# A change to a kernel

A Trainium2 kernel in raw Bass. Each change is traced through the code before it is run; then its result is given, and at the end why.

## The inputs

From the reference program:

~~~python
D_MODEL = 1024
BATCH = 1
SEQ = 256
DEPTH = 1
CONV_A_WIDTH = 512
CONV_A_K = 3
DN_HEADS = 8
DN_DK = 128
DN_DV = 128
DN_CONV_K = 5
CHUNK = 64
DN_QK = DN_HEADS * DN_DK
DN_VW = DN_HEADS * DN_DV
N_BRANCH = 2
D_FF = 2816
N_MOD = 9
EPS = 1e-6
SPLIT_SIZES = (
    CONV_A_WIDTH,
    CONV_A_WIDTH,
    CONV_A_WIDTH,
    2 * DN_QK + DN_VW,
    DN_VW,
    4 * DN_HEADS,
    N_BRANCH * D_MODEL,
)
IN_COLS = sum(SPLIT_SIZES)
SPLIT_OFFSETS = tuple(int(v) for v in np.cumsum(SPLIT_SIZES)[:-1])
DEPTH_2 = 2
N_META = 16
RMS_EPS = 1e-6
D_FF_2 = 4 * D_MODEL
N_EVEN = (DEPTH_2 + 1) // 2
N_ODD = DEPTH_2 // 2
RWKV_HEAD = 64
RWKV_WIDTH = D_MODEL // 2
RWKV_HEADS = RWKV_WIDTH // RWKV_HEAD
DECAY_RANK = 64
ICLR_RANK = 64
GATE_RANK = 128
GN_EPS = RWKV_HEAD * 1e-5
POOL_WIDTH = D_MODEL - RWKV_WIDTH
POOL_WINDOWS = (2, 4, 8, 16)
POOL_GROUPS = len(POOL_WINDOWS)
POOL_GROUP_W = POOL_WIDTH // POOL_GROUPS
EVEN_IN = SHIFT_WIDTH + POOL_WIDTH
DIFF_HEADS = 8
SUBLN_EPS = 1e-5
def setup_inputs(seed=0):
    out = dict(first_inputs(seed))
    for name, value in second_inputs(seed + 1).items():
        if name != "x":
            out[name + "_2"] = value
    return out
def setup_inputs(seed=0):
    import zlib
    import numpy as np
    out = dict(_drawn_inputs(seed))
    spreads = {}
    factors = {'norm_ffn1': 4.367,
     'dn_norm': 35.334,
     'norm_ffn2': 29.41,
     'ev_w_up_2': 2.985,
     'ev_a0_2': 3.246,
     'ev_k_k_2': 102.653,
     'ev_ln_b_2': 3.651,
     'norm_mix': 3.01}
    for name, (base, spread) in spreads.items():
        noise = np.random.default_rng([zlib.crc32(name.encode()), seed]).standard_normal(out[name].shape)
        drawn = base * np.exp(spread * noise) if base else spread * noise
        out[name] = __import__('jax').numpy.asarray(drawn.astype(out[name].dtype))
    for name, factor in factors.items():
        out[name] = (out[name] * factor).astype(out[name].dtype)
    return out
~~~

## The kernel

This version passes the check below. Parts that the changes do not touch are left out, as marked.

~~~python
from contextlib import ExitStack
import numpy as np
import concourse.bass as bass
from concourse import mybir
F32 = mybir.dt.float32
F32R = mybir.dt.float32r
ALU = mybir.AluOpType
ACT = mybir.ActivationFunctionType
AX = mybir.AxisListType
P = 128
D = 1024
DT = D // P
T1 = 256
META = 16
T2 = T1 + META
# ... lines 16 to 19 left out
HEADS = 8
SLAB_K = 8
SLAB_N = 256
RING = 4
LANDED = 16
# ... lines 25 to 48 left out
class Section:
    def __init__(self, name, pairs, kts, pick, rs=1, taker="dve", ada0=None, flat=False):
        self.name, self.pairs, self.kts, self.pick, self.rs = name, pairs, kts, pick, rs
        self.g = len(kts)
        self.ada0, self.flat = ada0, flat
        self.taker, self.r0, self.s0, self.o0, self.t0, self.other = taker, 0, 0, 0, 0, None
class Plan:
    def __init__(self):
        self.sections = []
        self.raw = []
        self.s = self.o = 0
        self.taken = {"act": 0, "dve": 0}
    def add(self, sec, between=()):
        sec.r0, sec.s0, sec.o0 = len(self.raw), self.s, self.o
        sec.t0 = self.taken[sec.taker]
# ... lines 64 to 80 left out
def by_cols(name, kts, layer=0, c0=0):
# ... lines 82 to 103 left out
    return pick
EV_ORDER = (6, 2, 3, 0, 1, 4, 5)
# ... lines 106 to 112 stand in the diff
ADA_IN_MIX = (UPFRONT + BESIDE_UP) // 2
ADA_LATE = UPFRONT + BESIDE_UP + BESIDE_CA
# ... lines 115 to 117 left out
def make_plan():
# ... lines 119 to 123 left out
    S = {}
    def add(name, pairs, pick, kts=K8, between=(), **kw):
        S[name] = plan.add(Section(name, pairs, kts, pick, **kw), between)
# ... lines 127 to 140 left out
    late = ADA_SLABS - ADA_LATE
# ... lines 142 to 159 left out
    for r, (sec, n, g) in enumerate(plan.raw):
# ... lines 161 to 180 left out
def rope():
# ... lines 182 to 184 left out
def constants():
# ... lines 186 to 198 left out
    place, cols, at0 = {}, [], 0
# ... lines 200 to 214 left out
def build(nc, t, plan, S, const_cols, place):
    with ExitStack() as ctx:
        def sb(name, shape, dt=F32, c=ctx):
            return c.enter_context(nc.sbuf_tensor(name, shape, dt))
# ... lines 219 to 236 left out
        raw = sb("raw", [P, RING, SLAB_K, SLAB_N])
        w_at = nc.sbuf_base
        w_hi = sb("w_hi", [P, 2, SLAB_K, SLAB_N], F32R)
        w_lo = sb("w_lo", [P, 2, SLAB_K, SLAB_N], F32R)
# ... lines 241 to 243 left out
        x_hi = sb("x_hi", [P, DT, T2], F32R)
        x_lo = sb("x_lo", [P, DT, T2], F32R)
# ... lines 246 to 256 left out
        stat = sb("stat", [P, 4, T2])
        root_junk = sb("root_junk", [P, 1])
        c_act = sb("c_act", [P, DT])
        banks = [ctx.enter_context(nc.psum_tensor(f"bank{i}", [P, 512], F32)) for i in range(8)]
        def const(name, rows=P):
            a, b = place[name]
            return cst[0:rows, a:b]
# ... lines 264 to 274 left out
        raw_used = sem("raw_used")
        hi_done = sem("hi_done")
        slab_done = sem("slab_done")
        act_took = sem("act_took")
        dve_took = sem("dve_took")
# ... lines 280 to 284 left out
        def link(eng, who, ins):
            steps[who] += 1
            ins.then_inc(step[who], 1)
            eng.wait_ge(step[who], steps[who])
# ... lines 289 to 358 left out
        def act_pairs(act, sec, take, peeled=1, ahead=False, whole=True):
# ... lines 360 to 371 left out
        def dve_pairs(dve, sec, take, between=None, ahead=False, whole=True):
# ... lines 373 to 386 left out
        def keep_busy(stationary, moving, times, bank=7):
            for _ in range(times):
                nc.tensor.matmul(banks[bank][:, 0:moving.shape[-1]], stationary, moving, start=True, stop=True)
        def pe_pairs(pe, sec, xh, xl, L, after=None, norm=None, tile_ready=None, U=2, busy=0, begun=(), by_tiles=False, busy_bank=7, lead=None):
# ... lines 391 to 433 left out
        KA = SLAB // ADA_N
        def dve_ada(dve, blk, b, half, r, r_at, landed, k0=0, k1=KA, odd=stat_odd):
# ... lines 436 to 469 left out
        norm_count, mid_count, lo_count, hi_count, add_count = [0], [0], [0], [0], [0]
        n_add = sem("n_add")
        n_sq, n_sum, n_ms, n_y, n_mid, n_hi, n_lo = (sem(x) for x in ("n_sq", "n_sum", "n_ms", "n_y", "n_mid", "n_hi", "n_lo"))
        def root_tables(act):
            nc.scalar.activation(root_junk[:], col("eps_row", 0), ACT.Abs_reciprocal_sqrt)
        def inverse_root(dve, act_wait, act_done, ms, y, tmp, out, ms_wait=None, between=None):
# ... lines 476 to 483 left out
        class Norm:
            def __init__(self, src, L, a_cols, b_cols=None, prep=None, dst=None, add_to=None, folded=False):
# ... lines 486 to 494 left out
            def square(self, act, u, sq):
                nc.scalar.activation(sq[:, 2 * u:2 * u + 2], self.src[:, 2 * u:2 * u + 2], ACT.Square).then_inc(n_sq, 1)
# ... lines 497 to 502 left out
                        nc.tensor.matmul(banks[6][:, 0:self.L], const("ones"), sq[:, k], start=k == 0, stop=False)
                pe.wait_ge(n_sq, 4 * self.q + u + 1)
                for k in (2 * u, 2 * u + 1):
                    mm = nc.tensor.matmul(banks[6][:, 0:self.L], const("ones"), sq[:, k], start=k == 0, stop=k == DT - 1)
# ... lines 507 to 516 left out
            def root_on_act(self, act, L=None):
                self.rooted_on_act, L = True, L or self.L
                sums = banks[6][:, 0:L]
                act.wait_ge(n_sum, self.q + 1)
                nc.scalar.activation(stat[:, 1, 0:L], sums, ACT.Abs_reciprocal_sqrt, bias=col("eps_row", 0), scale=1.0 / D).then_inc(n_y, 1)
                nc.scalar.activation(stat[:, 0, 0:L], sums, ACT.Identity, bias=col("eps_row", 0), scale=1.0 / D).then_inc(n_ms, 1)
            def root_on_dve(self, dve):
                self.rooted_on_dve, L = True, self.L
                inverse_root(dve, n_y, self.q + 1, stat[:, 0, 0:L], stat[:, 1, 0:L], stat[:, 2, 0:L], stat[:, 3, 0:L], n_ms)
            def on_act(self, act, mid=None, between=None, between_at=0):
# ... lines 527 to 537 left out
            def on_dve(self, dve, mid=None):
# ... lines 539 to 558 left out
            def wait_tile(self, eng, k):
                eng.wait_ge(n_lo, self.lo0 + k + 1)
            def wait_scaled(self, eng, k):
                eng.wait_ge(n_mid, self.mid0 + k + 1)
        class LateNorm(Norm):
            def __init__(self, src, L, a_cols):
                Norm.__init__(self, src, L, a_cols)
                self.add0 = add_count[0]
                add_count[0] += 3
            def on_act(self, act, mid=None, between=None):
                for k in range(DT):
                    nc.scalar.activation(x_of(self.L)[0][:, k, 0:self.L], self.src[:, k], ACT.Identity, bias=0.0, scale=self.a_cols(k)).then_inc(n_hi, 1)
            def on_dve(self, dve, mid=None):
                for k in range(DT):
                    dve.wait_ge(n_hi, self.hi0 + k + 1)
                    nc.vector.scalar_tensor_tensor(out=x_of(self.L)[1][:, k, 0:self.L], in0=self.src[:, k], scalar=self.a_cols(k),
                                                   in1=x_of(self.L)[0][:, k, 0:self.L].bitcast(F32), op0=ALU.mult, op1=ALU.subtract).then_inc(n_lo, 1)
# ... lines 576 to 578 left out
            def add_squares(self, dve, sq, n):
                half = (4, 2, 1)[n]
                if n:
                    dve.wait_ge(n_add, self.add0 + n)
                else:
                    dve.wait_ge(n_sq, 4 * self.q + 4)
                nc.vector.tensor_tensor(sq[:, 0:half], sq[:, 0:half], sq[:, half:2 * half], ALU.add).then_inc(n_add, 1)
            def one_total(self, pe, sq):
                pe.wait_ge(n_add, self.add0 + 3)
                nc.tensor.matmul(banks[6][:, 0:self.L], const("ones"), sq[:, 0], start=True, stop=True).then_inc(n_sum, 1)
            def squared_on_dve(self, dve, rr):
# ... lines 590 to 595 stand in the diff
                    out=scale_col[:], in0=mod[:, 8 * scale:8 * scale + 8], scalar=1.0, in1=col(w_name, 0, 8), op0=ALU.add, op1=ALU.mult))
            return (lambda k: scale_col[:, k:k + 1]), (lambda k: mod[:, 8 * shift + k:8 * shift + k + 1]), prep
        h1 = h[:, :, META:T2]
        norm_ffn1 = Norm(h1, T1, *modulation("norm_ffn1", 0, 1))
# ... lines 600 to 617 left out
        def opening_dve(dve):
            dve.wait_ge(vec_in, 16)
            dve.wait_ge(c_ready, 1)
            def slab(a):
                blk, half = a // 2, a % 2
                dve_ada(dve, blk, blk % 2, half, a, a, LANDED * (a // RING + 1), odd=odd0[0][:])
# ... lines 624 to 650 left out
        class Chain:
            def __init__(self, tag):
                self.p_zero, self.p_ready, self.p_done, self.yu_ready, self.y_half, self.y_mid, self.y_done, self.whole_zero, self.whole_diag, self.whole_done = (
                    sem(f"{x}_{tag}") for x in ("p_zero", "p_ready", "p_done", "yu_ready", "y_half", "y_mid", "y_done", "whole_zero", "whole_diag", "whole_done"))
                self.grown = {"p": 0, "y": 0, "yu": 0, "mid": 0, "diag": 0, "whole": 0, "zero": 0, "clear": 0, "half": 0}
        class Inverse:
            def __init__(self, a_t, x, y, prod, whole, nh, C, flip, on, p_banks=(0, 1), y_banks=(4, 5)):
# ... lines 658 to 810 left out
            def __init__(self, parts, store):
                self.pairs = [(sec, n) for sec, pairs in parts for n in pairs]
                self.store = store
                self.done = {"pe": 0, "act": 0, "dve": 0}
                self.t0 = self.pairs[0][0].t0
            def slab(self, p):
                sec, n = self.pairs[p]
                return sec, 0, numbers(sec, None, 0, n, 0)
# ... lines 819 to 865 left out
            def on_dve(self, dve, upto):
                for m in range(self.done["dve"], upto):
                    if m % 4 == 3 and m // 4 + 2 < len(self.pairs):
                        split_lo(dve, self.slab(m // 4 + 2))
                self.done["dve"] = upto
        def swiglu(ups, down, gate, norm, then, first=False):
# ... lines 872 to 888 left out
                    def _(sp):
                        if first:
                            opening_sp(sp)
                        load_to(sp, down.r0 + 12 + RING)
# ... lines 893 to 908 left out
                        def square(i, u, U):
                            taken(act, down, None, u, 0)
                            then.square(act, u, sq)
# ... lines 912 to 1021 left out
        half_done, half_took, spilled = sem("half_done"), sem("half_took"), sem("spilled")
# ... lines 1023 to 1037 left out
            def _(sp):
                sp.dma_start(w_ba[:], t["w_ba"]).then_inc(small, 16)
                sp.dma_start(heads_row[:], t["heads"]).then_inc(small, 16)
                load_to(sp, S["qkv"].r0 + 12 + RING)
# ... lines 1042 to 1232 left out
                nc.tensor.matmul(banks[6][:, 256:288], const("ones")[0:1], heads_row[:].rearrange("p a b c -> p (a b c)"),
                                 start=True, stop=True).then_inc(ba_sem, 1)
# ... lines 1235 to 1248 left out
                                mm = nc.tensor.matmul(banks[6][:, 32 + 16 * d + 8 * c:40 + 16 * d + 8 * c], const("ones"), g_log[:, c, d], start=True, stop=True)
# ... lines 1250 to 1256 left out
                                mm = nc.tensor.matmul(banks[7][:, at0:at0 + 1], k_sq[:, m % 2, j, c * P:(c + 1) * P], const("ones")[:, 0:1], start=True, stop=True)
# ... lines 1258 to 1293 left out
            def _(sp):
                load_to(sp, S["gates1"].r0 + 1 + RING)
# ... lines 1296 to 1420 left out
            def _(pool):
                pool.wait_ge(a_done, 4)
                inverse[0].clear(pool)
                inverse[0].on_pool(pool)
                pool.wait_ge(a_done, 8)
                inverse[1].clear(pool)
                inverse[1].on_pool(pool)
# ... lines 1428 to 1603 left out
            def _(sp):
                sp.wait_ge(spilled, 16 * 8)
                sp.dma_start(four(zt[:]), stored_tiles(0)).then_inc(z_in, 16)
                sp.dma_start(four(gate[:, 0:DT]), stored_tiles(4)).then_inc(gate_in, 16)
                load_to(sp, S["w_out"].r0 + 4 + RING)
            @block.scalar
            def _(act):
                def square(n):
                    if n >= 2:
                        act.wait_ge(on_sum, n - 1)
                    nc.scalar.activation(osq[:, 2 * (n % 2):2 * (n % 2) + 2], o_sum[:, 2 * n:2 * n + 2], ACT.Square)
                    nc.scalar.activation(qsq[:, 2 * (n % 2):2 * (n % 2) + 2], q_t[:, 2 * n:2 * n + 2], ACT.Square, scale=0.128).then_inc(on_sq, 1)
# ... lines 1616 to 1664 left out
                    nc.tensor.matmul(out, const("ones"), osq[:, 2 * (n % 2):2 * (n % 2) + 2], start=True, stop=False)
                    nc.tensor.matmul(out, const("ones"), qsq[:, 2 * (n % 2):2 * (n % 2) + 2], start=False, stop=True).then_inc(on_sum, 1)
# ... lines 1667 to 1739 left out
        def g_row(layer, k):
            return lambda ft: col("norm_g_2", (layer * 4 + k) * DT + ft)
        class BothNorms(Norm):
            def __init__(self, sq_both, sq_meta, n_sq2):
                Norm.__init__(self, h, T2, None, folded=True)
                add_count[0] += 2
                self.sq_both, self.sq_meta, self.n_sq2 = sq_both, sq_meta, n_sq2
# ... lines 1747 to 1757 left out
                        nc.tensor.matmul(banks[5][:, 0:META], const("ones"), self.sq_meta[:, k], start=k == 0, stop=k == DT - 1)
# ... lines 1759 to 1762 left out
                    nc.tensor.matmul(banks[6][:, 0:T1], const("ones"), sq[:, k], start=k == 0, stop=False)
                for k in (0, 1):
                    nc.tensor.matmul(banks[5][:, META:T2], const("ones"), self.sq_both[:, k], start=k == 0, stop=False)
                pe.wait_ge(n_sq, 4 * self.q + 4)
                for k in (6, 7):
                    mm = nc.tensor.matmul(banks[6][:, 0:T1], const("ones"), sq[:, k], start=False, stop=k == DT - 1)
# ... lines 1769 to 1771 left out
                    nc.tensor.matmul(banks[5][:, META:T2], const("ones"), self.sq_both[:, k], start=False, stop=k == DT - 1)
# ... lines 1773 to 1781 left out
            def on_act(self, act, mid, between):
                self.root_on_act(act, T1)
                between()
                act.wait_ge(q["ms2"], 1)
                nc.scalar.activation(stat[:, 1], stat[:, 0], ACT.Abs_reciprocal_sqrt, bias=col("eps_row", 0)).then_inc(q["y2"], 1)
                Norm.on_act(self, act, mid)
# ... lines 1788 to 1840 left out
        with nc.Block() as block:
            @block.sync
            def _(sp):
                sp.dma_start(w_up[:], t["ev_ups"][:, 0]).then_inc(q["ev_small"], 16)
                sp.dma_start(g_up[:], t["ev_ups"][:, 1]).then_inc(q["ev_small"], 16)
                load_to(sp, S["ev_u"].r0 + 2 + RING)
# ... lines 1847 to 1960 left out
            def _(pe):
# ... lines 1962 to 1979 left out
                def beside_u(i, n, U):
                    if n == 0:
                        pe.wait_ge(q["kk_ms"], 1)
                        pe.wait_ge(q["sh_done"], VAL2 + 1)
                        for c in range(3):
                            C = min(P, T2 - c * P)
# ... lines 1986 to 2037 left out
        with nc.Block() as block:
            @block.sync
            def _(sp):
                sp.dma_start(pool_wc[:], t["pool_w"]).then_inc(m["pw"], 16)
# ... lines 2042 to 2218 left out
            def _(act):
                def square(c):
                    C = min(P, T2 - c * P)
                    act.wait_ge(m["d2"], c + 1)
                    if c:
                        act.wait_ge(m["ms"], c)
                    nc.scalar.activation(dev2[0:C], dev[0:C, c], ACT.Square).then_inc(m["d2_sq"], 1)
                def root(c):
                    C = min(P, T2 - c * P)
# ... lines 2228 to 2233 left out
                def outputs(c):
                    C = min(P, T2 - c * P)
# ... lines 2236 to 2272 left out
            def _(dve):
# ... lines 2274 to 2331 left out
                def solved(c):
                    C = min(P, T2 - c * P)
                    dve.wait_ge(m["ww"], c + 1)
                    nc.vector.tensor_copy(w_r[0:C], banks[1][0:C]).then_inc(m["ww_out"], 1)
                def right_side(c):
                    C = min(P, T2 - c * P)
                    dve.wait_ge(m["rr"], c + 1)
                    nc.vector.tensor_copy(rhs_r[0:C], banks[0][0:C]).then_inc(m["rr_out"], 1)
                def centred(c):
                    C = min(P, T2 - c * P)
# ... lines 2342 to 2346 left out
                def variance(c):
                    C = min(P, T2 - c * P)
# ... lines 2349 to 2351 left out
                def normed(c):
                    C = min(P, T2 - c * P)
# ... lines 2354 to 2441 left out
        def plain(sec, xh, xl, dst, before=None, norm=None, then=None, L=T2, store=None, begun=()):
            late_then = isinstance(then, LateNorm)
            with ExitStack() as c, nc.Block() as block:
                uid[0] += 1
                tile = lambda name, n=L: sb(f"{name}{uid[0]}", [P, DT, n], c=c)
                mid = tile("mid", before.L if before else L) if before or norm else None
                sq = tile("sq") if norm else None
                @block.sync
                def _(sp):
                    load_to(sp, sec.r0 + sec.pairs * sec.g + RING)
                    if store:
                        store(sp, norm)
# ... lines 2454 to 2477 left out
                def _(dve):
                    if before:
                        before.on_dve(dve, mid)
                    dve_pairs(dve, sec, lambda i, u, U: norm.fold(dve, u, sq) if norm else None)
                    if norm:
                        norm.on_dve(dve, mid)
                @block.tensor
                def _(pe):
# ... lines 2486 to 2490 left out
                    if then and not late_then:
                        for u in range(4):
                            then.total(pe, u, sq)
        def mixer_out(sec, layer, tag, hs, L, xh=x_hi, xl=x_lo, begun=()):
            with ExitStack() as c:
                out = sb(f"mixed{tag}", [P, DT, L], c=c)
                norm, then = Norm(out, L, g_row(layer, 1), add_to=hs, folded=True), LateNorm(hs, L, g_row(layer, 2))
# ... lines 2498 to 2509 stand in the diff
                hid_lo = sb(f"mh_lo{layer}", [P, FF2T, pitch], F32R, c)[:, :, 0:L]
                relu = sb(f"relu{layer}", [P, 2, 2, L], c=c)
                sq = sb(f"relu2{layer}", [P, 2, 2, L], c=c)
                mid = over_x[:, 1, :, 0:L]
                s_sq, s_hi, s_lo = (sem(f"{x}{layer}") for x in ("mlp_sq", "mlp_hi", "mlp_lo"))
                with nc.Block() as block:
                    @block.sync
                    def _(sp):
                        load_to(sp, down.r0 + down.pairs * down.g + RING)
                        if store:
                            store(sp, norm)
                    @block.scalar
                    def _(act):
# ... lines 2523 to 2537 left out
                        act_pairs(act, up, take, ahead=True, whole=False)
                        split_hi_ahead(act, down)
                        take(None, up.pairs - 1, 1)
                        def square(i, u, U):
                            taken(act, down, None, u, 0)
# ... lines 2543 to 2549 stand in the diff
                    @block.vector
                    def _(dve):
                        dve.sem_inc(s_lo, 2)
                        before.on_dve(dve)
                        def low_part(i, u, U):
                            b, n = u % 2, at(i, U, u)
                            dve.wait_ge(s_hi, n + 1)
                            nc.vector.tensor_tensor(hid_lo[:, bass.ds(n * 2, 2)], sq[:, b], hid_hi[:, bass.ds(n * 2, 2)].bitcast(F32), ALU.subtract).then_inc(s_lo, 1)
                            if i is None and u == 14:
                                before.squared_on_dve(dve, rr[:])
                        def add_squares(i, u, U):
                            if i is None and u == 13:
                                before.add_squares(dve, squares, 0)
                            if i is None and u == 14:
                                before.add_squares(dve, squares, 1)
                                before.add_squares(dve, squares, 2)
# ... lines 2566 to 2568 left out
                        def scaled(i, u, U):
                            norm.fold(dve, u, squares)
                            outputs_ready(dve, down, None, u, 0)
                            for j in range(2):
# ... lines 2573 to 2579 stand in the diff
                            if i is None and u == 14:
                                before.one_total(pe, squares)
# ... lines 2582 to 2601 stand in the diff
        v_at = sb("v_at", [P, 3, HEADS, P], c=at_)
        by_sin = sb("by_sin", [P, 2, 2, T2], c=at_)
        turning = sb("turning", [P, P + 2 * T2], c=at_)
        rotate, cos_t, sin_t = turning[:, 0:P], turning[:, P:P + T2], turning[:, P + T2:P + 2 * T2]
        prob = sb("prob", [P, 2, 2, T2], c=at_)
# ... lines 2607 to 2612 stand in the diff
        lam_row = sb("lam_row", [1, 4, 64], c=at_)
# ... lines 2614 to 2620 stand in the diff
        names = ("sq", "sum", "ms", "y", "mid", "hi", "lo")
        b_ = {n: sem("b_" + n) for n in names}
        GROUPS, UNITS, STREAMED = 4, 2 * HEADS, 12
        units = [(head, qt) for head in range(HEADS) for qt in range(2)]
        woven = [S[f"od_{x}{g}"] for g in range(GROUPS) for x in "qkv"] + [S["od_out"]]
        slots = range(-4, UNITS + 6)
# ... lines 2627 to 2632 stand in the diff
        def score_banks(n):
            return (4, 5) if n > STREAMED and n % 2 else (2, 3)
# ... lines 2635 to 2638 left out
        def slab(p):
            return woven[p], 0, numbers(woven[p], None, 0, 0, 0)
        def target(g, kind, j):
            return q_at[:, 2 * g + j] if kind == 0 else k_at[:, 2 * g + j]
        def kept(kind):
# ... lines 2644 to 2649 left out
        with nc.Block() as block:
            @block.sync
            def _(sp):
                sp.dma_start(turning[:], t["turning"]).then_inc(a["turn"], 16)
                sp.dma_start(lam_row[:], t["od_lambda_2"]).then_inc(a["lam"], 16)
                load_to(sp, S["od_out"].r0 + 1 + RING)
            @block.tensor
            def _(pe):
                def quarter(m):
                    p, j, k0 = m // 4, m // 2 % 2, 4 * (m % 2)
                    sec, _, (r, r_at, s, s_at, _) = slab(p)
                    cols = kept(p % 3)
                    if m % 4 == 0:
                        pe.wait_ge(raw_used, r + 1 + RING)
                        if p == 0:
                            keep_busy(w_hi[:, s_at % 2, 0, 0:P], w_hi[:, s_at % 2, 1], FIRST_BUSY)
                    if k0 == 0 and p:
                        if j:
                            taken(pe, woven[p - 1], None, 0, 0)
                        else:
                            pe.wait_ge(a["half_took"], p)
# ... lines 2671 to 2677 stand in the diff
                        nc.tensor.matmul(out, hi, x_lo[:, k, cols], start=False, stop=False)
# ... lines 2679 to 2684 stand in the diff
                    if kind:
                        pe.wait_ge(a["rope"], 4 * g + 2)
                    elif g:
                        pe.wait_ge(a["v_out"], 2 * g)
                    n = T2 - kept(kind).start
                    for j in range(2):
                        pe.wait_ge(a["by_sin"], 4 * g + 2 * kind + j + 1)
                        nc.tensor.matmul(banks[4 + j][:, 0:n], rotate, by_sin[:, kind, j, 0:n], start=True, stop=True).then_inc(a["rot"], 1)
                def rows_of_values(g):
                    half_took = 3 * g + 3
# ... lines 2695 to 2706 left out
                def scores(n):
                    head, qt, C, K = dims(n)
# ... lines 2709 to 2718 left out
                def transposed_weights(n):
                    head, qt, C, K = dims(n)
# ... lines 2721 to 2727 left out
                def weighted_values(n):
                    head, qt, C, K = dims(n)
# ... lines 2730 to 2748 left out
                    nc.tensor.matmul(sum_bank(g)[:].rearrange("p (j n) -> p j n", j=2), const("ones"), asq[:], start=True, stop=True).then_inc(b_["sum"], 1)
# ... lines 2750 to 2762 left out
                for s in slots:
# ... lines 2764 to 2767 left out
                        scores(s)
                    if s in SUMMED:
# ... lines 2770 to 2775 stand in the diff
                        transposed_weights(s - 2)
# ... lines 2777 to 2787 left out
                        begin_out()
# ... lines 2789 to 2794 stand in the diff
                def turn_products(g, kind, j):
                    p = 3 * g + kind
                    half_ready(dve, p, j)
                    if g == 0 and kind == 0 and j == 0:
# ... lines 2799 to 2808 stand in the diff
                    for j in range(2):
                        dve.wait_ge(a["rot"], 4 * g + 2 * kind + j + 1)
                        if j:
                            taken(dve, woven[p], None, 0, 0)
                        else:
                            dve.wait_ge(a["half_took"], p + 1)
                        y = target(g, kind, j)
                        nc.vector.tensor_tensor(y, y, banks[4 + j][:, 0:n], ALU.add).then_inc(a["rope"], 1)
                def unit(n):
                    now, before = 0 <= n < UNITS, 0 <= n - 1 < UNITS
                    if now:
                        head, qt, C, K = dims(n)
                        b = n % 2
                        two = [banks[x] for x in score_banks(n)]
# ... lines 2823 to 2827 left out
                    if before:
                        _, _, C1, K1 = dims(n - 1)
                        b1 = (n - 1) % 2
                        m_ = smx[0:C1, b1]
                    if now:
                        dve.wait_ge(step["dve"], masked)
                        for comp in range(2):
# ... lines 2835 to 2841 stand in the diff
                        dve.wait_ge(step["dve"], inverse)
                        weight = mark("dve", nc.vector.tensor_tensor(m_[:, 8:9], m_[:, 7:8], lam[0:C1], ALU.mult))
                        if n >= 3:
                            dve.wait_ge(u_["tr"], n - 2)
                        first = mark("dve", nc.vector.tensor_scalar(attn[0:C1, b1, 0:K1], prob[0:C1, b1, 0, 0:K1], m_[:, 6:7], None, ALU.mult))
                    if before:
                        dve.wait_ge(step["dve"], max(first, weight))
                        nc.vector.scalar_tensor_tensor(out=attn[0:C1, b1, 0:K1], in0=prob[0:C1, b1, 1, 0:K1], scalar=m_[:, 8:9], in1=attn[0:C1, b1, 0:K1],
                                                       op0=ALU.mult, op1=ALU.add).then_inc(u_["attn"], 1)
# ... lines 2851 to 2853 left out
                def normed(g):
                    inverse_root(dve, b_["y"], g + 1, art[:, g % 2], art[:, 2 + g % 2], art[:, 4], art[:, 5])
                    nc.vector.scalar_tensor_tensor(out=both(o_at, g), in0=both(o_at, g), scalar=sub_w[:], in1=art[:, 5], op0=ALU.mult, op1=ALU.mult).then_inc(b_["mid"], 1)
# ... lines 2857 to 2874 stand in the diff
                        if i == 2:
# ... lines 2876 to 2880 left out
                        mean_square(SUMMED[s])
# ... lines 2882 to 2894 stand in the diff
                    for group in ROOTED.get(s - 2, ()):
                        low(group)
            @block.scalar
            def _(act):
# ... lines 2899 to 2901 left out
                def copy_values(g, j):
                    half_ready(act, 3 * g + 2, j)
                    if g:
                        act.wait_ge(a["vr"], 2 * g)
                    nc.scalar.activation(v_t2[:, j], banks[j][:, 0:T2], ACT.Copy).then_inc(act_took if j else a["half_took"], 1)
# ... lines 2907 to 2915 stand in the diff
                    act.wait_ge(u_["nmax"], n + 1)
                    if n >= 2:
# ... lines 2918 to 2924 stand in the diff
                    act.wait_ge(u_["tr"], n + 1)
                    if n >= 2:
                        act.wait_ge(u_["pv"], n - 1)
                    for kt in range(qt + 2):
                        R = min(P, K - kt * P)
                        ins = nc.scalar.activation(attn_tr[0:R, n % 2, kt, 0:C], banks[6][0:R, kt * P:kt * P + C], ACT.Copy)
                    ins.then_inc(u_["tr_out"], 1)
                def head_out(head):
# ... lines 2933 to 2936 left out
                    act.wait_ge(u_["o_out"], head + 1)
                    nc.scalar.activation(asq[:, head % 2], o_at[:, head], ACT.Square).then_inc(b_["sq"], 1)
                def root(g):
                    act.wait_ge(b_["ms"], g + 1)
                    nc.scalar.activation(art[:, 2 + g % 2], art[:, g % 2], ACT.Abs_reciprocal_sqrt).then_inc(b_["y"], 1)
# ... lines 2942 to 2950 stand in the diff
                        value_rows(s // 4)
# ... lines 2952 to 2955 left out
                    if 0 <= s - 2 < UNITS:
# ... lines 2957 to 2962 stand in the diff
                        root(group)
# ... lines 2964 to 2967 left out
                        split_next(3 * g + 2)
# ... lines 2969 to 2974 stand in the diff
                norm.wait_tile(sp, k)
                sp.dma_start(t["out"][:, k], h1[:, k]).then_inc(stored, 16)
            sp.wait_ge(stored, 16 * DT)
        mlp(S["mlp1_1"], S["mlp2_1"], 1, before_mlp, lambda: None, h1, T1, store)
# ... lines 2979 to 2987 left out
    plan, S = make_plan()
# ... lines 2989 to 3011 left out
~~~

## The check

Each version is built for the chip and then run in the instruction-level simulator with its race detector on. The run must end, and the outputs must be finite and agree with the reference within bounds. A version can fail by a data race, a semaphore race, a deadlock, NaN or inf, wrong values, a read of memory that it has not written, or a refusal by the build. The simulator fills memory that was never written with NaN and refuses most reads of bytes that still belong to an earlier tile.

## Change 1, to the kernel above

~~~diff
--- before.py
+++ after.py
@@ -106,7 +106,7 @@
 NEEDED = P
 GAP_BUSY, LATE_BUSY, FIRST_BUSY, TAIL_BUSY = 40, 32, 20, 8
 LEVEL_BUSY, STEP_BUSY, END_BUSY = 12, 8, 24
-UP_BUSY, RECURRENT_BUSY = 28, 50
+UP_BUSY, RECURRENT_BUSY, SEAM_BUSY = 28, 50, 12
 X_BEFORE = 112
 OPEN_BUSY = (2, 5, 9, 7, 3)
 ADA_SLABS, UPFRONT, BESIDE_UP, BESIDE_CA = 36, 8, FF1T, 2
@@ -590,6 +590,10 @@
                 L = self.L
                 inverse_root(dve, n_y, self.q + 1, stat[:, 0, 0:L], stat[:, 1, 0:L], stat[:, 2, 0:L], stat[:, 3, 0:L], n_ms)
                 link(dve, "dve", nc.vector.tensor_tensor(rr, stat[:, 3, 0:L], stat[:, 3, 0:L], ALU.mult))
+        class AttentionNorm(LateNorm):
+            def __init__(self, src, L, a_cols):
+                LateNorm.__init__(self, src, L, a_cols)
+                lo_count[0] -= DT
         def modulation(w_name, shift, scale):
             def prep(dve):
                 link(dve, "dve", nc.vector.scalar_tensor_tensor(
@@ -2498,12 +2502,13 @@
                 plain(sec, xh, xl, out, norm=norm, then=then, L=L, begun=begun)
             return then
         def mlp(up, down, layer, before, make_then, hs, L, store=None):
-            whole = ExitStack()
-            out = sb(f"down_out{layer}", [P, DT, L], c=whole)
+            kept, whole = ExitStack(), ExitStack()
+            out = sb(f"down_out{layer}", [P, DT, L], c=kept)
             squares = sb(f"late_sq{layer}", [P, DT, L], c=whole)
             rr = sb(f"late_rr{layer}", [P, L], c=whole)
             norm = Norm(out, L, g_row(layer, 3), add_to=hs, folded=True)
             then = make_then()
+            late = isinstance(then, AttentionNorm)
             with ExitStack() as c:
                 pitch = -(-L // 64) * 64
                 hid_hi = sb(f"mh_hi{layer}", [P, FF2T, pitch], F32R, c)[:, :, 0:L]
@@ -2543,7 +2548,7 @@
                             norm.square(act, u, squares)
                         act_pairs(act, down, square, ahead=True)
                         norm.on_act(act)
-                        if then:
+                        if then and not late:
                             for u in range(4):
                                 norm.wait_tile(act, 2 * u + 1)
                                 then.square(act, u, squares)
@@ -2573,7 +2578,10 @@
                                 ins = nc.vector.tensor_tensor(out[:, 2 * u + j], out_bank(down, u, j)[:, 0:L], rr[:], ALU.mult)
                             ins.then_inc(dve_took, 1)
                         dve_pairs(dve, down, scaled, ahead=True)
-                        norm.on_dve(dve, mid)
+                        if late:
+                            norm.root_on_dve(dve)
+                        else:
+                            norm.on_dve(dve, mid)
                     @block.tensor
                     def _(pe):
                         def one_total(i, u, U):
@@ -2582,20 +2590,24 @@
                         pe_pairs(pe, up, *x_of(L), L, one_total, norm=before)
                         pe_pairs(pe, down, hid_hi, hid_lo, L, tile_ready=lambda k: pe.wait_ge(s_lo, 2 + k // 2 + 1))
                         norm.total(pe, 3, squares)
-                        if then:
+                        if late:
+                            keep_busy(hid_hi[:, 0, 0:P], hid_hi[:, 1, 0:T1], SEAM_BUSY)
+                        elif then:
                             keep_busy(hid_hi[:, 0, 0:P], hid_hi[:, 1, 0:T1], GAP_BUSY)
                             for u in range(4):
                                 then.total(pe, u, squares)
             whole.close()
+            if late:
+                return then, norm, out, kept
+            kept.close()
             return then
         before_mlp = mixer_out(S["ev_out"], 0, "0", h, T2, begun=POOL_TILES)
-        before_attention = mlp(S["mlp1_0"], S["mlp2_0"], 0, before_mlp, lambda: Norm(h, T2, g_row(1, 0)), h, T2)
+        before_attention, mlp_norm, mlp_out, mlp_kept = mlp(S["mlp1_0"], S["mlp2_0"], 0, before_mlp, lambda: AttentionNorm(h, T2, g_row(1, 0)), h, T2)
         end_of_stage()
         LAM_INIT = float(0.8 - 0.6 * np.exp(-0.3))
         od = ExitStack()
         o_hi, o_lo = (sb(n, [P, HEADS, T1], F32R, od) for n in ("o_hi", "o_lo"))
         at_ = ExitStack()
-        mid_od = sb("mid_od", [P, DT, T2], c=at_)
         q_at, o_at = (sb(n, [P, HEADS, T1], c=at_) for n in ("q_at", "o_at"))
         k_at = sb("k_at", [P, HEADS, T2], c=at_)
         v_t2 = sb("v_t2", [P, 2, T2], c=at_)
@@ -2607,6 +2619,8 @@
         attn = sb("attn", [P, 2, T2], c=at_)
         attn_tr = sb("attn_tr", [P, 2, 3, P], c=at_)
         smx = sb("smx", [P, 2, 10], c=at_)
+        cos_k, sin_k = (sb(n, [P, T2], c=at_) for n in ("cos_k", "sin_k"))
+        root_q, root_k = (sb(n, [P, 4], c=at_) for n in ("root_q", "root_k"))
         asq = sb("asq", [P, 2, T1], c=at_)
         art = sb("art", [P, 6, 2, T1], c=at_)
         sub_w = sb("sub_w", [P, 1], c=at_)
@@ -2614,7 +2628,7 @@
         lam_p = sb("lam_p", [1, 2, 64], c=at_)
         lam_s = sb("lam_s", [1, 4], c=at_)
         lam = sb("lam", [P, 1], c=at_)
-        names = ("turn", "lam", "lam_x", "lam_e", "lam_mm", "half_done", "half_took", "by_sin", "rot", "rope", "vr", "v_out")
+        names = ("turn", "lam", "lam_x", "lam_e", "lam_mm", "half_done", "half_took", "by_sin", "rot", "rope", "vr", "v_out", "x_low", "root", "root_mm", "root_col", "turn_k")
         a = {n: sem("a_" + n) for n in names}
         names = ("sc", "mask", "max", "nmax", "exp", "p0", "attn", "tr", "tr_out", "pv", "o_out")
         u_ = {n: sem("u_" + n) for n in names}
@@ -2627,6 +2641,7 @@
         SUMMED = {8: 0, 12: 1, 16: 2, 19: 3}
         ROOTED = {8: (0,), 16: (1, 2), 19: (3,)}
         OUT_BEGUN = 6
+        ROOT_COLUMNS = [(META, P), (META + P, P), (0, P), (P, P), (2 * P, META)]
         def dims(n):
             head, qt = units[n]
             return head, qt, P, META + (qt + 1) * P
@@ -2671,7 +2686,7 @@
                     out = banks[j][:, 0:T2 - cols.start]
                     for k in range(k0, k0 + 4):
                         if p == 0 and j == 0:
-                            before_attention.wait_tile(pe, k)
+                            pe.wait_ge(a["x_low"], k + 1)
                         hi = w_hi[:, s_at % 2, k, j * P:(j + 1) * P]
                         lo = w_lo[:, s_at % 2, k, j * P:(j + 1) * P]
                         nc.tensor.matmul(out, hi, x_hi[:, k, cols], start=k == 0, stop=False)
@@ -2679,6 +2694,11 @@
                         mm = nc.tensor.matmul(out, lo, x_hi[:, k, cols], start=False, stop=k == 7)
                     if k0:
                         mm.then_inc(slab_done if j else a["half_done"], 1)
+                def root_columns():
+                    pe.wait_ge(a["root"], 1)
+                    for n, (t0, size) in enumerate(ROOT_COLUMNS):
+                        mm = nc.tensor.matmul(banks[6][0:size, 300 + n:301 + n], stat[0:1, 3, t0:t0 + size], const("ones")[0:1, 0:1], start=True, stop=True)
+                    mm.then_inc(a["root_mm"], 1)
                 def rotated(g, kind):
                     if g == 0 and kind == 0:
                         pe.wait_ge(a["turn"], 16)
@@ -2770,6 +2790,10 @@
                         group_sum(SUMMED[s])
                     if STREAMED < s < UNITS + 2:
                         keep_busy(w_hi[:, woven[11].s0 % 2, 0, 0:P], w_hi[:, woven[11].s0 % 2, 1], TAIL_BUSY, 1)
+                    if s == -3:
+                        before_attention.one_total(pe, mlp_out)
+                    if s == -1:
+                        root_columns()
                     if s < STREAMED:
                         quarter(first + 1)
                     if 0 <= s - 2 < UNITS:
@@ -2789,6 +2813,11 @@
                     if s == -1:
                         pe.wait_ge(a["lam_x"], 2)
                         nc.tensor.matmul(banks[6][:, 0:1], const("ones")[0:1], lam_s[0:1, 3:4], start=True, stop=True).then_inc(a["lam_mm"], 1)
+            @block.gpsimd
+            def _(pool):
+                sec, g, (r, r_at, s, s_at, landed) = slab(1)
+                pool.wait_ge(hi_done, s + 1)
+                nc.gpsimd.tensor_tensor(w_lo[:, s_at % 2], raw[:, r_at % RING], w_hi[:, s_at % 2].bitcast(F32), ALU.subtract).then_inc(raw_used, 1)
             @block.vector
             def _(dve):
                 scale = 64 ** -0.5
@@ -2799,10 +2828,13 @@
                         dve.wait_ge(a["turn"], 16)
                     if g:
                         dve.wait_ge(a["rot"], 4 * (g - 1) + 2 * kind + j + 1)
+                    if g == 0 and kind == 1 and j == 0:
+                        dve.wait_ge(a["turn_k"], 2)
                     cols = kept(kind)
                     n = T2 - cols.start
-                    nc.vector.tensor_tensor(by_sin[:, kind, j, 0:n], banks[j][:, 0:n], sin_t[:, cols], ALU.mult).then_inc(a["by_sin"], 1)
-                    nc.vector.tensor_tensor(target(g, kind, j), banks[j][:, 0:n], cos_t[:, cols], ALU.mult).then_inc(dve_took if j else a["half_took"], 1)
+                    cos_x, sin_x = (cos_k, sin_k) if kind else (cos_t, sin_t)
+                    nc.vector.tensor_tensor(by_sin[:, kind, j, 0:n], banks[j][:, 0:n], sin_x[:, cols], ALU.mult).then_inc(a["by_sin"], 1)
+                    nc.vector.tensor_tensor(target(g, kind, j), banks[j][:, 0:n], cos_x[:, cols], ALU.mult).then_inc(dve_took if j else a["half_took"], 1)
                 def turned(g, kind):
                     n = T2 - kept(kind).start
                     p = 3 * g + kind
@@ -2835,7 +2867,7 @@
                             ins = nc.vector.reduce_max(smx[0:C, b, comp:comp + 1], two[comp][0:C, 0:K], AX.X)
                         top = mark("dve", ins)
                         dve.wait_ge(step["dve"], top)
-                        nc.vector.tensor_scalar(smx[0:C, b, 2:4], smx[0:C, b, 0:2], -scale, None, ALU.mult).then_inc(u_["nmax"], 1)
+                        nc.vector.tensor_scalar(smx[0:C, b, 2:4], smx[0:C, b, 0:2], root_q[0:C, 2 + qt:3 + qt], None, ALU.mult).then_inc(u_["nmax"], 1)
                     if before:
                         dve.wait_ge(u_["exp"], n)
                         inverse = mark("dve", nc.vector.reciprocal(m_[:, 6:8], m_[:, 4:6]))
@@ -2857,18 +2889,45 @@
                 def low(g):
                     dve.wait_ge(b_["hi"], g + 1)
                     nc.vector.tensor_tensor(both(o_lo, g), both(o_at, g), both(o_hi, g).bitcast(F32), ALU.subtract).then_inc(b_["lo"], 1)
-                before_attention.on_dve(dve, mid_od)
-                split_lo(dve, slab(1))
+                def residual_and_low():
+                    for n in range(DT + 4):
+                        if n < DT:
+                            nc.vector.scalar_tensor_tensor(out=mlp_out[:, n], in0=mlp_out[:, n], scalar=mlp_norm.a_cols(n), in1=stat[:, 3],
+                                                           op0=ALU.mult, op1=ALU.mult).then_inc(n_mid, 1)
+                        k = n - 2
+                        if 0 <= k < DT:
+                            dve.wait_ge(n_mid, mlp_norm.mid0 + k + 1)
+                            nc.vector.tensor_tensor(h[:, k], h[:, k], mlp_out[:, k], ALU.add).then_inc(n_lo, 1)
+                        k = n - 4
+                        if k >= 0:
+                            dve.wait_ge(n_hi, before_attention.hi0 + k + 1)
+                            nc.vector.scalar_tensor_tensor(out=x_lo[:, k], in0=h[:, k], scalar=before_attention.a_cols(k), in1=x_hi[:, k].bitcast(F32),
+                                                           op0=ALU.mult, op1=ALU.subtract).then_inc(a["x_low"], 1)
+                def root_of_keys():
+                    inverse_root(dve, n_y, before_attention.q + 1, stat[:, 0], stat[:, 1], stat[:, 2], stat[:, 3], n_ms)
+                    dve.sem_inc(a["root"], 1)
+                    nc.vector.tensor_tensor(sin_k[:], sin_t, stat[:, 3], ALU.mult).then_inc(a["turn_k"], 1)
+                    nc.vector.tensor_tensor(cos_k[:], cos_t, stat[:, 3], ALU.mult).then_inc(a["turn_k"], 1)
+                def root_columns_out():
+                    dve.wait_ge(a["root_mm"], 1)
+                    nc.vector.tensor_scalar(root_q[:, 0:2], banks[6][:, 300:302], scale, None, ALU.mult)
+                    nc.vector.tensor_scalar(root_q[:, 2:4], banks[6][:, 300:302], -scale, None, ALU.mult)
+                    nc.vector.tensor_copy(root_k[:, 0:2], banks[6][:, 302:304])
+                    nc.vector.tensor_copy(root_k[0:META, 2:3], banks[6][0:META, 304:305]).then_inc(a["root_col"], 1)
+                residual_and_low()
+                before_attention.add_squares(dve, mlp_out, 0)
                 dve.wait_ge(a["lam"], 16)
                 link(dve, "dve", nc.vector.tensor_tensor(lam_p[:], lam_row[:, 0:4:2], lam_row[:, 1:4:2], ALU.mult))
                 nc.vector.reduce_sum(lam_s[:, 0:2], lam_p[:], AX.X).then_inc(a["lam_x"], 1)
                 link(dve, "dve", nc.vector.tensor_scalar(sub_w[:], col("od_subln_w_2", 0), 1.0 - LAM_INIT, None, ALU.mult))
-                dve.wait_ge(a["lam_e"], 1)
-                link(dve, "dve", nc.vector.tensor_tensor(lam_s[:, 2:3], lam_s[:, 1:2], lam_s[:, 0:1], ALU.subtract))
-                nc.vector.tensor_scalar(lam_s[:, 3:4], lam_s[:, 2:3], -LAM_INIT, None, ALU.add).then_inc(a["lam_x"], 1)
+                def lam_of_exponentials():
+                    dve.wait_ge(a["lam_e"], 1)
+                    link(dve, "dve", nc.vector.tensor_tensor(lam_s[:, 2:3], lam_s[:, 1:2], lam_s[:, 0:1], ALU.subtract))
+                    nc.vector.tensor_scalar(lam_s[:, 3:4], lam_s[:, 2:3], -LAM_INIT, None, ALU.add).then_inc(a["lam_x"], 1)
                 for s in slots:
                     i, g = s % 4, s // 4 + 1
                     if s == 0:
+                        root_columns_out()
                         dve.wait_ge(a["lam_mm"], 1)
                         link(dve, "dve", nc.vector.tensor_copy(lam[:], banks[6][:, 0:1]))
                     if s < STREAMED:
@@ -2882,13 +2941,22 @@
                     if s < STREAMED:
                         if i == 0:
                             turn_products(g, 0, 0)
+                        if s == -4:
+                            before_attention.add_squares(dve, mlp_out, 1)
+                            before_attention.add_squares(dve, mlp_out, 2)
                         if i == 1:
                             turn_products(g, 0, 1)
+                        if s == -3:
+                            root_of_keys()
+                        if s == -2:
+                            lam_of_exponentials()
                         if i == 2:
                             turn_products(g, 1, 1)
                         if i == 3:
                             turned(g, 1)
                         if i and 3 * g + i + 1 < len(woven):
+                            if s == -3:
+                                dve.wait_ge(raw_used, slab(1)[2][0] + 1 + RING)
                             split_lo(dve, slab(3 * g + i + 1))
                     for group in ROOTED.get(s - 1, ()):
                         normed(group)
@@ -2907,9 +2975,12 @@
                 def value_rows(g):
                     two = lambda x: x.rearrange("p (a n) -> p a n", n=P)
                     act.wait_ge(a["vr"], 2 * g + 1)
-                    nc.scalar.activation(v_at[:, 0:2, 2 * g:2 * g + 2], banks[4][:].rearrange("p (c j n) -> p c j n", c=2, j=2), ACT.Copy).then_inc(a["v_out"], 1)
+                    act.wait_ge(a["root_col"], 1)
+                    for c in range(2):
+                        ins = nc.scalar.activation(v_at[:, c, 2 * g:2 * g + 2], two(banks[4][:, 2 * c * P:2 * (c + 1) * P]), ACT.Copy, scale=root_k[:, c:c + 1])
+                    ins.then_inc(a["v_out"], 1)
                     act.wait_ge(a["vr"], 2 * g + 2)
-                    nc.scalar.activation(v_at[0:META, 2, 2 * g:2 * g + 2], two(banks[5][0:META, 0:2 * P]), ACT.Copy).then_inc(a["v_out"], 1)
+                    nc.scalar.activation(v_at[0:META, 2, 2 * g:2 * g + 2], two(banks[5][0:META, 0:2 * P]), ACT.Copy, scale=root_k[0:META, 2:3]).then_inc(a["v_out"], 1)
                 def exponentials(n):
                     head, qt, C, K = dims(n)
                     b = n % 2
@@ -2918,7 +2989,7 @@
                         act.wait_ge(u_["attn"], n - 1)
                     for comp in range(2):
                         ins = nc.scalar.activation(prob[0:C, b, comp, 0:K], banks[score_banks(n)[comp]][0:C, 0:K], ACT.Exp, bias=smx[0:C, b, 2 + comp:3 + comp],
-                                                   scale=64 ** -0.5, accum_out=smx[0:C, b, 4 + comp:5 + comp])
+                                                   scale=root_q[0:C, qt:qt + 1], accum_out=smx[0:C, b, 4 + comp:5 + comp])
                     ins.then_inc(u_["exp"], 1)
                 def tr_copy(n):
                     head, qt, C, K = dims(n)
@@ -2942,9 +3013,13 @@
                 def high(g):
                     act.wait_ge(b_["mid"], g + 1)
                     nc.scalar.activation(both(o_hi, g), both(o_at, g), ACT.Copy).then_inc(b_["hi"], 1)
-                before_attention.on_act(act, mid_od, lambda: split_hi(act, slab(1)))
-                act.wait_ge(a["lam_x"], 1)
-                nc.scalar.activation(lam_s[:, 0:2], lam_s[:, 0:2], ACT.Exp).then_inc(a["lam_e"], 1)
+                for k in range(DT):
+                    act.wait_ge(n_lo, mlp_norm.lo0 + k + 1)
+                    nc.scalar.activation(x_hi[:, k], h[:, k], ACT.Identity, bias=0.0, scale=before_attention.a_cols(k)).then_inc(n_hi, 1)
+                    if k == 1:
+                        split_hi(act, slab(1))
+                    if k % 2:
+                        before_attention.square(act, k // 2, mlp_out)
                 for s in slots:
                     i, g = s % 4, s // 4 + 1
                     if i == 1 and 1 <= s <= STREAMED + 1:
@@ -2957,6 +3032,11 @@
                         tr_copy(s - 2)
                     if s < STREAMED and i in (1, 2):
                         split_next(3 * g + i - 1)
+                    if s == -3:
+                        before_attention.root_on_act(act)
+                    if s == -2:
+                        act.wait_ge(a["lam_x"], 1)
+                        nc.scalar.activation(lam_s[:, 0:2], lam_s[:, 0:2], ACT.Exp).then_inc(a["lam_e"], 1)
                     if s >= 4 and s % 2 == 0 and (s - 4) // 2 < HEADS:
                         head_out((s - 4) // 2)
                     for group in ROOTED.get(s, ()):
@@ -2969,6 +3049,7 @@
         at_.close()
         before_mlp = mixer_out(S["od_out"], 1, "1", h1, T1, o_hi, o_lo, range(OUT_BEGUN))
         od.close()
+        mlp_kept.close()
         stored = sem("stored")
         def store(sp, norm):
             for k in range(DT):
~~~

### Trace

1. Hunks in order.
   - SEAM_BUSY = 12.
   - `AttentionNorm`: a LateNorm that gives back DT of `lo_count`.
   - `mlp`: `out` moves to a stack `kept`. In the late case, ACT squares, the add into h and the totals leave the block, and DVE runs only `root_on_dve`.
   - Attention allocations: `mid_od` goes; `cos_k`, `sin_k`, `root_q`, `root_k` and five semaphores arrive.
   - PE: quarters wait on `x_low`; `one_total` at s=-3; `root_columns` at s=-1 into bank 6, columns 300..304.
   - Pool: low split of slab 1.
   - DVE: key products use `cos_k`/`sin_k`; the max uses `root_q`; `residual_and_low`, `root_of_keys` and `root_columns_out` are new; lam moves to s=-2.
   - ACT: values scaled by `root_k`, Exp by `root_q`; high parts and squares before the slots; root at s=-3; lam exponential at s=-2.
   - `mlp_kept.close()` follows `od.close()`.

2. Stacks. Is the order of closing nested? `out` is entered before `squares` and `rr`, and `whole` closes first. `od` and `at_` are opened above `out`; `at_` closes, then `od`, then `mlp_kept`. It is nested, and layer 1 reaches `kept.close()`.

3. Space. The larger printed attention tiles, in bytes: o_hi/o_lo 16384, q_at/o_at 16384, k_at 8704, v_t2 2176, v_at 12288, by_sin 4352, turning 2688, prob 4352, attn 2176, attn_tr 3072, asq 2048, art 12288, cos_k/sin_k 2176, mlp_out 8704; about 97.8 KB. The MLP block of layer 0 holds hid_hi/hid_lo 81920 (FF2T=32, pitch 320), relu and sq 8704, out and squares 17408, rr 1088: about 109 KB over the same base. The MLP remains the larger of the two.

4. Counts of `n_lo` and `n_mid`. `norm` is made before `make_then()`, so `mlp_norm.lo0` = L. `residual_and_low` increments `n_mid` 8 times and `n_lo` 8 times, in place of `norm.on_dve`. The attention norm's low parts go to `a["x_low"]`, so `lo_count` ends at L+8, equal to the increments. `n_hi` gets 8 from ACT. How Norm counts `n_mid` for a LateNorm is left out, as are lines 576 to 578; nothing printed contradicts the count.

5. Residual loop. n=0: mlp_out[:,0] scaled, n_mid +1. n=2: waits mid0+1, adds into h[:,0], n_lo +1. n=4: waits hi0+1, writes x_lo[:,0], x_low 1. ACT at k=0 waits lo0+1 before x_hi[:,0]. Last trip n=11, k=7: x_low 8. Could the squares overwrite mlp_out early? At k=1 ACT has waited lo0+2, so both adds that read mlp_out[:,0:2] are complete. At k=7 likewise for 6:8. DVE's second read of h[:,k] follows `n_hi`, which follows `n_lo`; closed. The Trainium skill says DVE program order alone does not make a read after write safe, and every such read here has its wait.

6. stat[:,3] at the seam. `root_on_dve` wrote it in the earlier block. `squared_on_dve` reads stat[:,3] directly after `inverse_root` in passing code, which points to a finished result at its return. The same holds for `dve.sem_inc(a["root"], 1)`, a sequencer increment that would otherwise fire early.

7. Total. `add_squares(…,0)` waits 4q+4 squares, then add0+1 and add0+2 are waited before the next halves; `one_total` waits add0+3. ACT `root_on_act` waits `n_sum` and reads bank 6; DVE waits `n_y` and `n_ms`. PE writes bank 6 again in `root_columns` only after `a["root"]`, so after ACT's reads. Closed.

8. Deadlock at slots -4 to -1. There are 48 quarters over 16 slots, three per slot. PE slot -4: m=0,1,2. DVE's first product needs m=1, then the adds follow. PE slot -3: m=3, `one_total` after DVE slot -4, m=4 after Pool's slab 1. ACT's root needs `n_sum`; DVE's root needs ACT. Slot -2: DVE waits `lam_e`; ACT, in front of that exponential, runs `split_next(1)`, which would need slab 1 done at m=7. m=6 and m=7 need only `dve_took` of slab 0, incremented in DVE slot -3. No cycle in the printed lines. The first `turn_products(0,1,0)` call is left out; were it before `root_of_keys`, `turn_k` would hang. The printed branch `i == 2` is its likely home.

9. Pool and `raw_used`. Pool adds one for slab 1, once `hi_done` reaches s+1. DVE's next increment is slab 2 at s=-3, i=1 (3·0+1+1=2), preceded by the wait on `slab(1)[2][0] + 1 + RING`, and index 2 of `slab` is the numbers tuple. The increments are ordered, so m=4 cannot be released by the wrong one. Operands are all SBUF, legal for GpSimd. The former reader of that w_lo slot is in an earlier block.

10. Root columns. lhsT is stat[0:1,3,t0:t0+size], rhs 1×1, so out is [size,1]. Columns 0,1 start at tokens 16 and 144: the two query tiles. Columns 2,3,4 start at 0, 128, 256: the value rows, the last of 16. `root_q[:,0:2]` and `[:,2:4]` read all 128 rows, written by size 128; column 304 is read only on 0:META. `start=True` clears bits, not data, so no column is lost. The later `link` on lam orders these writes before DVE's own scalar reads; `nmax` and `root_col` order ACT's.

11. Arithmetic. Rotation mixes channels of one token, so scaling sin and cos by the key root scales the rotated key. The query root enters Exp's scale and, negated, the bias; values get `root_k`. META offsets agree. The mask lines are left out; a large negative mask survives a positive scale.

12. `value_rows`. banks[4][:, 2cP:2(c+1)P] split as (a n) is the old (c j n) at c. The `v_out` count stays two per group. ACT first reads it at s=1, after DVE's s=0.

13. Bank 6 at slot 0. DVE reads columns 300..304 after `root_mm`; PE's lam matmul writes column 0 later in slot -1, and DVE waits `lam_mm` only after those reads. Can they meet? The skill's PSUM page warns that a bank × quadrant shared at once is a collision whatever the columns. In slot -1 DVE ends with `split_lo(slab(4))`, which needs ACT's high split of slab 4; that needs slab 2's w_hi slot free, so PE's m=11. The lam matmul comes in the same PE slot, with its inputs ready since s=-2. Between m=11 and DVE's read lie two 2048-element passes, microseconds each. No semaphore orders the pair, but bytes are disjoint and the times lie far apart. Transposes enter bank 6 at s=2, behind `attn`.

14. Weighing. No certain fault was found. The riskiest new access is DVE's bank 6 read beside the lam matmul, held apart by the slab 4 split rather than by a direct wait; next is the unseen place of `turn_products(0,1,0)`. The sharing of mlp_out is closed by `act.wait_ge(n_lo, mlp_norm.lo0 + k + 1)`. The forecast is a pass, with a bank conflict as the likeliest alternative.

Verdict before the run: it passes the check (chance of passing: 72 in 100).

### Result

The version failed with a data race.

~~~text
PsumBankConflict: PSUM bank conflict (core 0): DVE READ(bank6) and the earlier PE WRITE(bank6) both use PSUM bank 6, partitions 0-31, and nothing orders them: the earlier instruction is PE instruction #9881 and engine DVE is only synchronized with PE instructions through #9880.
Prior Instruction I-14035 :  PE Matmult wait:S[a_lam_x]>=2 out=[dt.float32@bank6_set:[[512, 128], [1, 1]]] in=[dt.float32@lam_s_set+3:[[4, 1], [1, 1]], dt.float32@cst_set:[[1472, 1], [1, 128]]] start_tensor_calc=True stop_tensor_calc=True tile_size=(32, 128) tile_position=(0, 0)  update:S[a_lam_mm]++1
Current Instruction I-14962 : DVE TensorScalarPtr wait:S[a_root_mm]>=1 out=[dt.float32@root_q_set:[[4, 128], [1, 2]]] in=[dt.float32@bank6_set+300:[[512, 128], [1, 2]], 0.125] op0=AluOpType.mult reverse0=False op1=AluOpType.bypass reverse1=False apply_transpose=False is_tensor_scalar_addr=False is_scalar_tensor_tensor=False is_tensor_tensor_scan=False negate_second_output=False 
~~~

## Trying a fix

Step 13 names this pair: PE #9881, I-14035, is the lam matmul into bank 6; I-14962 is DVE's read at column 300, whose `a_root_mm` wait covers PE only through #9880. Timing is no order. Reading after the existing `lam_mm` wait covers both PE writes.

~~~diff
--- before.py
+++ after.py
@@ -2928,6 +2928,6 @@
                     i, g = s % 4, s // 4 + 1
                     if s == 0:
+                        dve.wait_ge(a["lam_mm"], 1)
                         root_columns_out()
-                        dve.wait_ge(a["lam_mm"], 1)
                         link(dve, "dve", nc.vector.tensor_copy(lam[:], banks[6][:, 0:1]))
                     if s < STREAMED:
~~~

PE issues the lam matmul after `root_columns` in slot -1, so `lam_mm` orders all of DVE's bank 6 reads at slot 0. DVE already made that wait at slot 0, and nothing in front of the lam matmul waits for `root_col`, the one increment that now stands behind it, so no new deadlock or count arises. The lam copy's `link` still follows the `root_q` writes, and later bank 6 transposes wait for `attn`. The remaining risk is a second fault in later code, such as wrong values or a semaphore race, that this stop hid. Chance of passing: 83 in 100.

The patched version passed the check.

The pass confirms that `lam_mm` orders the reads in `root_columns_out()` after both PE writes to bank 6; it was not run on a chip. The patch cures the fault and gives up only a start of those reads before the lam matmul ends. That wait now covers the one on `root_mm` too. The forecast's "later bank 6 transposes wait for `attn`" rests on left-out lines. The first sentence of the try gives #9880 to the `a_root_mm` wait, but the message gives it to engine DVE as a whole. That wait alone reaches only the last matmul of `root_columns()`, and at s = -1 `quarter(first + 1)` stands between that matmul and the lam matmul.

## Why change 1 failed

The deciding rule stands in the Trainium skill's PSUM page: two engines must be kept apart per bank × quadrant, not per address. Before the change, the `lam_mm` wait stood before DVE's slot-0 read of bank 6.

An overlap on a chip would raise `PSUM_COLLISION` and can spoil the read. Whether the two instructions overlap in time there was not run.

The trace in hindsight. Step 13 found the exact pair and the bank × quadrant rule, then dropped it: "No semaphore orders the pair, but bytes are disjoint and the times lie far apart." Disjoint bytes do not help under the rule it had just cited. Estimated time is no ordering: the chain it built through `split_lo(slab(4))` reaches at most PE's m = 11, which likely comes before the lam matmul in the PE stream (the call is left out), and then orders nothing after it. The printed order was enough: `root_columns_out()` stands above `dve.wait_ge(a["lam_mm"], 1)`, and the lam matmul stands below `root_columns()`.

Step 14 repeats the error with "held apart by the slab 4 split".

To carry over. When a change adds or moves an access to a PSUM bank that another engine also accesses, find for each access of the other engine to the same bank × quadrant the semaphore wait, chain of waits or draining barrier that orders the two one way or the other, whatever the columns, reads against reads included. A distance in estimated time does not count as such an order.
